# A change to a kernel

A Trainium2 kernel in Tile. Each change is traced through the code before it is run; then its result is given, and at the end why.

## The inputs

From the reference program:

~~~python
D_MODEL = 2048
BATCH = 1
SEQ = 256
DEPTH = 1
CTX_LEN = 256
GRID_W = 64
Q_BLOCK = 128
ROPE_THETA = 10000.0
EPS = 1e-6
ADA_CHUNKS = 6
A_HEADS = 16
A_KV_HEADS = 4
A_HEAD_DIM = 128
B_HEADS = 8
B_HEAD_DIM = 64
B_V_DIM = 2 * B_HEAD_DIM
A_Q = A_HEADS * A_HEAD_DIM
A_KV = A_KV_HEADS * A_HEAD_DIM
B_QK = B_HEADS * 2 * B_HEAD_DIM
B_V = B_HEADS * B_V_DIM
KV_WIDTH = 2 * A_KV + B_QK + B_V
IN_WIDTH = KV_WIDTH + A_Q + B_QK + 2 * D_MODEL
D_FF = -(-8 * D_MODEL // (3 * 256)) * 256
kernel_name = "hybrid_gqa_diffattn_prefix_dit_block"
_drawn_inputs = setup_inputs
def setup_inputs(seed: int = 0) -> dict:
    key = jax.random.key(seed)
    ks = jax.random.split(key, 24)
    f32 = jnp.float32
    L = DEPTH
    def w(k, shape, fan_in, s=1.0):
        return jax.random.normal(k, shape, f32) * (s * fan_in ** -0.5)
    def gain(k, shape):
        return 1.0 + 0.05 * jax.random.normal(k, shape, f32)
    return {
        'x': jax.random.normal(ks[0], (BATCH, SEQ, D_MODEL), f32),
        'c': jax.random.normal(ks[1], (BATCH, D_MODEL), f32),
        'ctx': jax.random.normal(ks[2], (BATCH, CTX_LEN, D_MODEL), f32),
        'c_ctx': jax.random.normal(ks[3], (D_MODEL,), f32),
        'w_ada': w(ks[4], (L, D_MODEL, ADA_CHUNKS * D_MODEL), D_MODEL, 0.5),
        'b_ada': 0.02 * jax.random.normal(ks[5], (L, ADA_CHUNKS * D_MODEL), f32),
        'norm1_g': gain(ks[6], (L, D_MODEL)),
        'w_in': w(ks[7], (L, D_MODEL, IN_WIDTH), D_MODEL),
        'q_norm_a': gain(ks[8], (L, A_HEAD_DIM)),
        'k_norm_a': gain(ks[9], (L, A_HEAD_DIM)),
        'q_norm_b': gain(ks[10], (L, B_HEAD_DIM)),
        'k_norm_b': gain(ks[11], (L, B_HEAD_DIM)),
        'lam_q1': 0.1 * jax.random.normal(ks[12], (L, B_HEAD_DIM), f32),
        'lam_k1': 0.1 * jax.random.normal(ks[13], (L, B_HEAD_DIM), f32),
        'lam_q2': 0.1 * jax.random.normal(ks[14], (L, B_HEAD_DIM), f32),
        'lam_k2': 0.1 * jax.random.normal(ks[15], (L, B_HEAD_DIM), f32),
        'subln_g': gain(ks[16], (L, B_V_DIM)),
        'w_br_a': w(ks[17], (L, A_Q, D_MODEL), A_Q),
        'w_br_b': w(ks[18], (L, B_V, D_MODEL), B_V),
        'w_out': w(ks[19], (L, D_MODEL, D_MODEL), D_MODEL),
        'norm2_g': gain(ks[20], (L, D_MODEL)),
        'w_ff_gate': w(ks[21], (L, D_MODEL, D_FF), D_MODEL),
        'w_ff_up': w(ks[22], (L, D_MODEL, D_FF), D_MODEL),
        'w_ff_down': w(ks[23], (L, D_FF, D_MODEL), D_FF),
    }
def setup_inputs(seed=0):
    import zlib
    import numpy as np
    out = dict(_drawn_inputs(seed))
    spreads = {}
    factors = {'norm1_g': 8.0,
     'q_norm_a': 8.0,
     'k_norm_a': 8.0,
     'q_norm_b': 8.0,
     'k_norm_b': 8.0,
     'lam_q1': 8.0,
     'lam_k1': 4.166,
     'lam_q2': 64.0,
     'lam_k2': 8.0,
     'subln_g': 7.505,
     'norm2_g': 3.681}
    for name, (base, spread) in spreads.items():
        noise = np.random.default_rng([zlib.crc32(name.encode()), seed]).standard_normal(out[name].shape)
        drawn = base * np.exp(spread * noise) if base else spread * noise
        out[name] = __import__('jax').numpy.asarray(drawn.astype(out[name].dtype))
    for name, factor in factors.items():
        out[name] = (out[name] * factor).astype(out[name].dtype)
    return out
~~~

## The kernel

This version passes the check below. Parts that the changes do not touch are left out, as marked.

~~~python
import math
from contextlib import ExitStack, nullcontext
import numpy as np
import concourse.bass as bass
import concourse.tile as tile
from concourse import mybir
from concourse._compat import with_exitstack
from concourse.masks import make_identity
F32 = mybir.dt.float32
F32R = mybir.dt.float32r
AF = mybir.ActivationFunctionType
ALU = mybir.AluOpType
AX = mybir.AxisListType
P = 128
D = 2048
NKT = D // P
SEQ = 256
CTX = 256
GRID_W = 64
ROPE_THETA = 10000.0
EPS = 1e-6
AH, AKV, AD = 16, 4, 128
BH, BD, BV = 8, 64, 128
KVW = 3072
# ... lines 25 to 28 left out
DFF = 5632
LAM_INIT = 0.8 - 0.6 * math.exp(-0.3 * 0)
CG = 512
WK = 2
WRAW = 7
BIG = 15
WHI = 3
WLO = 3
TURN = 3
TURN2 = 5
STEPS = ((0, 1), (1, 1), (2, 2), (4, 4), (8, 4), (12, 4))
@with_exitstack
def hybrid_block(ctx: ExitStack, tc: tile.TileContext, t: dict, out: bass.AP):
    nc = tc.nc
    big = ctx.enter_context(tc.tile_pool(name="big", bufs=BIG))
    wp = ctx.enter_context(tc.tile_pool(name="wp", bufs=3))
    tab = ctx.enter_context(tc.tile_pool(name="tab", bufs=1))
    scr = ctx.enter_context(tc.tile_pool(name="scr", bufs=2))
    sm = ctx.enter_context(tc.tile_pool(name="sm", bufs=4))
    dram = ctx.enter_context(tc.tile_pool(name="dram", bufs=1, space=bass.MemoryType.DRAM))
    psum = ctx.enter_context(tc.tile_pool(name="psum", bufs=2, space=bass.MemoryType.PSUM))
    def big_tile(name, dt=F32):
        return big.tile([P, 2048], dt, tag="big", name=name)
    def mm_ps(name="mm"):
        return psum.tile([P, CG], F32, tag="mm", bufs=4, name=name)
    def tp_ps(name="tp"):
        return psum.tile([P, CG], F32, tag="tp", bufs=2, name=name)
    def s_ps(name="s"):
        return psum.tile([P, CG], F32, tag="s", bufs=2, name=name)
    def scratch(name, n=CG, dt=F32, tag="scr", bufs=3):
        return scr.tile([P, n], dt, tag=tag, bufs=bufs, name=name)
    def small(name, n):
        return sm.tile([P, n], F32, tag=f"sm{n}", name=name)
    ident = tab.tile([P, P], F32, name="ident")
    make_identity(nc, ident)
    neghalf = tab.tile([P, 8], F32, name="neghalf")
    nc.gpsimd.memset(neghalf, -0.5)
    ones = tab.tile([P, 32], F32, name="ones")
    nc.gpsimd.memset(ones, 1.0)
    cst = scratch("cst", CG, tag="sq", bufs=2).rearrange("p (k m) -> p k m", m=32)
    nc.gpsimd.memset(cst, 0.0)
    head = scratch("head", P)[0:80, :]
    nc.sync.dma_start(out=head, in_=t["head"])
    warm = small("warm", 1)
    nc.scalar.activation(out=warm, in_=neghalf[:, 0:1], func=AF.Silu)
    sums = tab.tile([P, 24], F32, name="sums")
    ssq, r_tok = sums[:, 0:16].rearrange("p (i q) -> p i q", i=4), sums[:, 20:24]
    nc.gpsimd.memset(sums, EPS)
    tok_in = {}
    def load_tokens(src, i):
        tok_in[i] = big_tile(f"tok{i}")
        for h in range(2):
            nc.sync.dma_start(out=tok_in[i][:, h * 2 * CG:(h + 1) * 2 * CG],
                              in_=src[0, i % 2 * P:(i % 2 + 1) * P, h * 2 * CG:(h + 1) * 2 * CG])
    load_tokens(t["x"], 2)
    nc.scalar.activation(out=head[0:32, :], in_=head[0:32, :], func=AF.Silu)
    hps = tp_ps("hps")
    nc.tensor.transpose(out=hps[:, 0:80], in_=head, identity=ident[0:80, 0:80])
    nc.vector.tensor_copy(out=cst[:, :, 0:2], in_=hps[:, 0:32].rearrange("p (w k) -> p k w", w=2))
    vt = tab.tile([P, 80], F32, name="vt")
    nc.vector.tensor_copy(out=vt, in_=hps[:, 0:80])
    sc = vt[:, 0:32].rearrange("p (w k) -> p w k", w=2)
    bada = vt[:, 32:64]
    g1 = vt[:, 64:80]
    last_pow = []
    def rstd_of(ss, n, dim, name, by=1.0):
        r = small(name, n)
        nc.vector.tensor_scalar(out=r, in0=ss, scalar1=by / dim, scalar2=EPS * by, op0=ALU.mult, op1=ALU.add)
        last_pow.append(nc.gpsimd.tensor_tensor(out=r, in0=r, in1=neghalf[:, 0:n], op=ALU.pow))
        return r
    def squares_act(i, c0=CG, c1=3 * CG, late=None):
        mid = tok_in[i][:, c0:c1]
        with tc.issue_after(late.ins) if late else nullcontext():
            nc.scalar.activation(out=mid, in_=mid, func=AF.Square, scale=D ** -0.5, accum_out=ssq[:, i, 0:1])
    def squares_dve(i, parts=(0, 3), late=None):
        with tc.issue_after(late.ins) if late else nullcontext():
            for n, q in enumerate(parts):
                src = tok_in[i][:, q * CG:(q + 1) * CG]
                dst = src if q else scratch("junk", tag="p", bufs=4)
                held = nc.vector.scalar_tensor_tensor(out=dst, in0=src, scalar=1.0 / D, in1=src, op0=ALU.mult, op1=ALU.mult,
                                                      accum_out=ssq[:, i, 1 + n:2 + n])
        return held
    def row_norm(i):
        r = r_tok[:, i:i + 1]
        nc.vector.tensor_reduce(out=r, in_=ssq[:, i, :], axis=AX.X, op=ALU.add)
        last_pow.append(nc.gpsimd.tensor_tensor(out=r, in0=r, in1=neghalf[:, 0:1], op=ALU.pow))
        xt = tok_in[i][:, 0:P]
        nc.vector.tensor_scalar(out=xt, in0=xt, scalar1=r, scalar2=None, op0=ALU.mult)
    r_of = []
    def spread_rstd():
        r_all = big_tile("r_all")[:, 0:4 * P].rearrange("p (i c) -> p i c", i=4)
        r_of.append(r_all)
        diag = scratch("diag")
        nc.vector.tensor_tensor(out=diag.rearrange("p (i c) -> p i c", i=4), in0=ident.unsqueeze(1).to_broadcast([P, 4, P]),
                                in1=r_tok.unsqueeze(2).to_broadcast([P, 4, P]), op=ALU.mult)
        ps = tp_ps("r_all")
        for g in range(4):
            nc.tensor.matmul(ps[32 * g:32 * g + 32, :], lhsT=ones, rhs=diag, start=True, stop=True)
        nc.scalar.copy(out=r_all, in_=ps.rearrange("p (i c) -> p i c", i=4))
    tok_t = {}
    def load_turned(q):
        tok_t[q] = big_tile(f"tok_t{q}").rearrange("p (i k c) -> p i k c", i=4, c=P)
        k0 = 1 if q == 0 else 0
        for i, nm in ((2, "x_t"), (0, "ctx_t")):
            nc.sync.dma_start(out=tok_t[q][:, i:i + 2, k0:], in_=t[nm][q].rearrange("p i (k c) -> p i k c", c=P)[:, :, k0:])
    def small_loads():
        kept = tab.tile([P, BV + AD + BD], F32, name="kept")
        nc.sync.dma_start(out=kept, in_=t["kept"].partition_broadcast(P).rearrange("p l d -> p (l d)"))
        used = scratch("used", 4 * BD + AD + BD, tag="p", bufs=4)
        nc.sync.dma_start(out=used, in_=t["used"].partition_broadcast(P).rearrange("p l d -> p (l d)"))
        turns_in = scratch("cs", 2 * AD + 2 * BD, tag="p", bufs=4)
        nc.sync.dma_start(out=turns_in, in_=t["rope"])
        lamv = used[:, 0:4 * BD].rearrange("p (i c) -> p i c", i=4)
        gains = {"ka": kept[:, BV:BV + AD], "kb": kept[:, BV + AD:], "qa": used[:, 4 * BD:4 * BD + AD], "qb": used[:, 4 * BD + AD:]}
        cosin = {"a": turns_in[:, 0:2 * AD].rearrange("p (i w c) -> p i w c", i=2, w=2),
                 "b": turns_in[:, 2 * AD:].rearrange("p (i w c) -> p i w c", i=2, w=2)}
        return lamv, kept[:, 0:BV], gains, cosin
    rope = {}
    neglam = sums[:, 8:9]
    def tables():
        for br, hd in (("a", AD), ("b", BD)):
            half = hd // 2
            for qk in ("q", "k"):
                g, tb = gains[qk + br], tab.tile([P, 2, 2, hd], F32, name=f"rp_{qk}{br}")
                for i in range(2):
                    for w in range(2):
                        for h in range(2):
                            nc.gpsimd.tensor_tensor(out=tb[:, i, w, h * half:(h + 1) * half], in0=cosin[br][:, i, w, :],
                                                    in1=g[:, h * half:(h + 1) * half], op=ALU.mult)
                rope[qk + br] = tb
    def lambdas():
        nc.vector.tensor_scalar(out=gsub, in0=gsub, scalar1=1.0 - LAM_INIT, scalar2=None, op0=ALU.mult)
        nc.vector.tensor_tensor(out=lamv[:, 0:2, :], in0=lamv[:, 0:2, :], in1=lamv[:, 2:4, :], op=ALU.mult)
        lam = small("lam", 2)
        nc.vector.tensor_reduce(out=lam, in_=lamv[:, 0:2, :], axis=AX.X, op=ALU.add)
        nc.scalar.activation(out=lam, in_=lam, func=AF.Exp)
        nc.vector.tensor_tensor(out=neglam, in0=lam[:, 1:2], in1=lam[:, 0:1], op=ALU.subtract)
        nc.vector.tensor_scalar(out=neglam, in0=neglam, scalar1=-LAM_INIT, scalar2=None, op0=ALU.add)
    last_hi, last_lo = [], []
    def load_raw(r0, c0, n=2):
        raw = wp.tile([P, WK, CG], F32, tag="wraw", bufs=WRAW, name="wraw")
        nc.sync.dma_start(out=raw[:, 0:n], in_=w_in[r0:r0 + P, c0:c0 + n * CG].rearrange("p (k c) -> p k c", c=CG))
        return raw
    def load_pair(r0, c0):
        return split_w(load_raw(r0, c0), WK)
    def load_w(src, r0, c0, nk=WK, in_big=False):
        raw = wp.tile([P, WK, CG], F32, tag="wraw", bufs=WRAW, name="wraw")
        nc.sync.dma_start(out=raw[:, 0:nk], in_=src[r0:r0 + nk * P, c0:c0 + CG].rearrange("(k p) c -> p k c", p=P))
        return split_w(raw, nk, in_big)
    def split_w(raw, nk, in_big=False, late=None):
        if in_big:
            both = big_tile("wbig", F32R).rearrange("p (h k c) -> p h k c", h=2, c=CG)
            hi, lo = both[:, 0], both[:, 1]
        else:
            hi = wp.tile([P, WK, CG], F32R, tag="whi", bufs=WHI, name="whi")
            lo = wp.tile([P, WK, CG], F32R, tag="wlo", bufs=WLO, name="wlo")
        with tc.issue_after(late[0].ins) if late else nullcontext():
            last_hi.append(nc.scalar.copy(out=hi[:, 0:nk], in_=raw[:, 0:nk]))
        with tc.issue_after(late[1].ins) if late else nullcontext():
            last_lo.append(nc.vector.tensor_tensor(out=lo[:, 0:nk], in0=raw[:, 0:nk], in1=hi[:, 0:nk].bitcast(F32), op=ALU.subtract))
        return hi, lo
    def mm3(ps, ah, al, wh, wl, first, last, skip=False):
        nc.tensor.matmul(ps, lhsT=ah, rhs=wh, start=first, stop=False, skip_group_check=skip)
        nc.tensor.matmul(ps, lhsT=ah, rhs=wl, start=False, stop=False, skip_group_check=skip)
        return nc.tensor.matmul(ps, lhsT=al, rhs=wh, start=False, stop=last, skip_group_check=skip)
    def split(hi, lo, src):
        nc.scalar.copy(out=hi, in_=src)
        return nc.vector.tensor_tensor(out=lo, in0=src, in1=hi.bitcast(F32), op=ALU.subtract)
    class Parts:
        def __init__(self, name, nkt):
            self.name, self.nkt, self.tiles = name, nkt, {}
        def tile4(self, g):
            if g not in self.tiles:
                self.tiles[g] = big_tile(f"{self.name}{g}", F32R).rearrange("p (h k c) -> p h k c", h=2, c=SEQ)
            return self.tiles[g]
        def at(self, kt, c0=0, n=SEQ):
            v = self.tile4(kt // 4)
            return v[:, 0, kt % 4, c0:c0 + n], v[:, 1, kt % 4, c0:c0 + n]
        def four(self, g, c0=0, n=SEQ):
            v = self.tile4(g)
            return v[:, 0, :, c0:c0 + n], v[:, 1, :, c0:c0 + n]
    w_in = t["w_in"][0]
    w_ada = t["w_ada"][0]
    xT = Parts("xT", NKT)
    acc = {}
    for nm, n in (("ka", 1), ("va", 1), ("kb", 2), ("vb", 2)):
        acc[nm] = [big_tile(f"{nm}{i}") for i in range(n)]
    kv_of = [("ka", 0), ("va", 0), ("kb", 0), ("kb", 1), ("vb", 0), ("vb", 1)]
    def ada_cond(k0, nk):
        ncol = nk * P
        kk = 2 * CG // ncol
        n0 = k0 * P * 2 * D // (P * 2 * CG)
        mod = []
        for part in range(2):
            aps = s_ps("ada")
            held = []
            for q in range(0, NKT, kk):
                wt = wp.tile([P, 2 * CG], F32, tag="wraw", bufs=WRAW, name="wada").rearrange("p (k c) -> p k c", c=ncol)
                nc.sync.dma_start(out=wt, in_=t["ada_t"][n0].rearrange("p (k c) -> p k c", c=ncol))
                n0 += 1
                held += [(q + j, wt[:, j, :]) for j in range(kk)]
                last = q + kk == NKT
                if len(held) < 4 * kk and not last:
                    continue
                for k, rhs in held:
                    g = k % 4
                    last_pe[0] = nc.tensor.matmul(aps[32 * g:32 * g + 32, 0:ncol], lhsT=cst[:, k, :], rhs=rhs, start=(k < 4), stop=(k >= NKT - 4))
                held = []
                if last:
                    asb = scratch("asb")
                    last_asb.append(nc.scalar.copy(out=asb[:, 0:ncol], in_=aps[:, 0:ncol]))
                yield None
                if last:
                    atp = tp_ps("atp")
                    for j in range(nk):
                        nc.tensor.transpose(out=atp[:, j * P:(j + 1) * P], in_=asb[:, j * P:(j + 1) * P], identity=ident)
                    m = small(f"mod{part}", 8)
                    mv = m[:, 0:2 * nk].rearrange("p (j w) -> p j w", w=2)
                    nc.vector.tensor_reduce(
                        out=mv, in_=atp[:, 0:ncol].rearrange("p (j g m) -> p j m g", g=4, m=32)[:, :, 0:2, :],
                        axis=AX.X, op=ALU.add)
                    nc.vector.tensor_tensor(out=mv, in0=mv,
                                            in1=bada[:, part * NKT + k0: part * NKT + k0 + nk].unsqueeze(2).to_broadcast([P, nk, 2]), op=ALU.add)
                    mod.append(mv)
        shift, scale = mod
        nc.vector.scalar_tensor_tensor(out=scale, in0=scale, scalar=1.0,
                                       in1=g1[:, k0:k0 + nk].unsqueeze(2).to_broadcast([P, nk, 2]), op0=ALU.add, op1=ALU.mult)
        cond_of[k0] = (shift, scale)
    last_pe, last_asb = [None], []
    cond_of = {}
    cT_of = {}
    def modulated(k0, nk):
        shift, scale = cond_of[k0]
        cT = big_tile("cT", F32R).rearrange("p (h k c) -> p h k c", h=2, c=CTX)
        cT_of[k0] = cT
        for w in range(2):
            for j in range(0, nk, 2):
                hx = scratch("hx")
                m = min(2, nk - j)
                kt, i0 = k0 + j, 2 - 2 * w
                v, k = (xT.tile4(kt // 4), kt % 4) if w == 0 else (cT, j)
                for jj in range(m):
                    z = hx[:, jj * SEQ:(jj + 1) * SEQ]
                    s_c, b_c = scale[:, j + jj, w:w + 1], shift[:, j + jj, w:w + 1]
                    nc.vector.scalar_tensor_tensor(out=z.rearrange("p (i c) -> p i c", i=2), in0=tok_t[kt // 4][:, i0:i0 + 2, kt % 4 + jj, :],
                                                   scalar=s_c, in1=r_of[0][:, i0:i0 + 2, :], op0=ALU.mult, op1=ALU.mult)
                    hi, lo = [v[:, x, k + jj, :] for x in range(2)]
                    nc.scalar.activation(out=hi, in_=z, func=AF.Identity, bias=b_c)
                    nc.vector.scalar_tensor_tensor(out=lo, in0=z, scalar=b_c, in1=hi.bitcast(F32), op0=ALU.add, op1=ALU.subtract)
                yield None
    firsts, last_first, first_hi = {}, [], []
    def keep_busy(n):
        idle = mm_ps("idle")
        with tc.issue_after(last_pe[0].ins):
            for _ in range(n):
                nc.tensor.transpose(out=idle[:, 0:P], in_=ident, identity=ident)
    turned_first = {}
    def turn_first(tok):
        turned_first[tok] = tp_ps("xtp")[:, 0:P]
        last_pe[0] = nc.tensor.transpose(out=turned_first[tok], identity=ident, in_=tok_in[tok][:, 0:P])
    def mod_first(tok):
        k0, nk = steps[0]
        shift, scale = cond_of[k0]
        w, c0 = (0, (tok - 2) * P) if tok >= 2 else (1, tok * P)
        if k0 not in cT_of:
            cT_of[k0] = big_tile("cT", F32R).rearrange("p (h k c) -> p h k c", h=2, c=CTX)
        tp = turned_first[tok]
        hx = scratch("hx")[:, 0:P]
        v = xT.tile4(0) if w == 0 else cT_of[k0]
        hi, lo = [v[:, x, 0, c0:c0 + P] for x in range(2)]
        first_hi.append(nc.scalar.activation(out=hi, in_=tp, func=AF.Identity, scale=scale[:, 0, w:w + 1], bias=shift[:, 0, w:w + 1]))
        nc.vector.tensor_scalar(out=hx, in0=tp, scalar1=scale[:, 0, w:w + 1], scalar2=shift[:, 0, w:w + 1], op0=ALU.mult, op1=ALU.add)
        last_first.append(nc.vector.tensor_tensor(out=lo, in0=hx, in1=hi.bitcast(F32), op=ALU.subtract))
        firsts[tok] = hi, lo
    def kv_first(tok, cgs):
        hi, lo = firsts[tok]
        ps = {cg: mm_ps() for cg in cgs}
        for cg in cgs:
            wh, wl = ws0[cg]
            nc.tensor.matmul(ps[cg], lhsT=hi, rhs=wh, start=True, stop=False)
            nc.tensor.matmul(ps[cg], lhsT=lo, rhs=wh, start=False, stop=False)
        for cg in cgs:
            last_pe[0] = nc.tensor.matmul(ps[cg], lhsT=hi, rhs=ws0[cg][1], start=False, stop=True)
        for cg in cgs:
            nm, idx = kv_of[cg]
            dst = acc[nm][idx][:, tok * CG:(tok + 1) * CG]
            if cg in (0, 4):
                nc.vector.tensor_copy(out=dst, in_=ps[cg])
            else:
                nc.scalar.copy(out=dst, in_=ps[cg])
    paired = {}
    def kv_group(k0, nk, cg, first=False):
        nm, idx = kv_of[cg]
        toks = (2, 3, 0, 1)
        ps = {}
        for tok in toks:
            ps[tok] = mm_ps()
        by = 1 if first else WK
        order = [(j, tok) for jj in range(0, nk, by) for tok in toks for j in range(jj, min(jj + by, nk))]
        wt = {}
        for n, (j, tok) in enumerate(order):
            if j // WK not in wt:
                if nk > 1:
                    wt[j // WK] = load_w(w_in, (k0 + j) * P, cg * CG, WK)
                else:
                    if cg % 2 == 0:
                        two = load_pair(k0 * P, cg * CG) if cg else load_w(w_in, k0 * P, 0, 1)
                        paired.update({cg + x: [h[:, x:x + 1] for h in two] for x in range(2)})
                    wt[0] = paired[cg]
            wh, wl = wt[j // WK]
            if tok >= 2:
                ah, al = xT.at(k0 + j, (tok - 2) * P, P)
            else:
                s0 = max(k for k in cT_of if k <= k0 + j)
                ah, al = [cT_of[s0][:, x, k0 + j - s0, tok * P:(tok + 1) * P] for x in range(2)]
            mm3(ps[tok], ah, al, wh[:, j % WK], wl[:, j % WK], j == 0, j == nk - 1)
            if j == nk - 1:
                dst = acc[nm][idx][:, tok * CG:(tok + 1) * CG]
                if first:
                    nc.scalar.copy(out=dst, in_=ps[tok])
                else:
                    nc.vector.tensor_tensor(out=dst, in0=ps[tok], in1=dst, op=ALU.add)
            if (n + 1) % (4 if first else 8) == 0 and n + 1 < len(order):
                yield None
        yield None
    def ada_pieces(a, chunk):
        for kt, hf in [(kt, hf) for kt in range(NKT) for hf in range(2)]:
            wt = wp.tile([P, 1024], F32, tag="wraw", bufs=WRAW, name="wada2")
            nc.sync.dma_start(out=wt, in_=w_ada[kt * P:(kt + 1) * P, chunk * D + hf * 1024: chunk * D + (hf + 1) * 1024])
            dst = a[:, hf * 1024:(hf + 1) * 1024]
            yield None
            with tc.issue_after(last_lo[-1].ins):
                if kt == 0:
                    nc.vector.tensor_scalar(out=dst, in0=wt, scalar1=sc[:, 0, 0:1], scalar2=None, op0=ALU.mult)
                else:
                    nc.vector.scalar_tensor_tensor(out=dst, in0=wt, scalar=sc[:, 0, kt:kt + 1], in1=dst, op0=ALU.mult, op1=ALU.add)
    row_d = dram.tile([4, 4, CG], F32, name="row_d")
    def rows_of(n, name):
        r = scratch(name)
        nc.gpsimd.dma_start(out=r, in_=t["rows"][n])
        return r
    def ada_row(a, i, sb, gr=None):
        ps = s_ps("adac")
        for g in range(4):
            nc.tensor.matmul(ps[32 * g:32 * g + 32, :], lhsT=ones, rhs=a[:, g * CG:(g + 1) * CG], start=True, stop=True)
        nc.vector.tensor_tensor(out=sb, in0=ps, in1=sb, op=ALU.add)
        if gr is not None:
            nc.vector.scalar_tensor_tensor(out=sb, in0=sb, scalar=1.0, in1=gr, op0=ALU.add, op1=ALU.mult)
        nc.gpsimd.dma_start(out=row_d[i], in_=sb.rearrange("(g m) c -> g m c", m=32)[:, 0, :])
    def ada_everywhere(name, i):
        a = big_tile(name)
        nc.gpsimd.dma_start(out=a, in_=row_d[i].rearrange("(l g) c -> l (g c)", l=1).partition_broadcast(P).rearrange("p l d -> p (l d)"))
        return a
    def norm_rope(src, br, qk, tok):
        hd = AD if br == "a" else BD
        nh = CG // hd
        half = hd // 2
        sq = scratch("sq", tag="sq", bufs=2)
        nc.scalar.activation(out=sq, in_=src, func=AF.Square)
        ss = small("ss", nh)
        nc.vector.tensor_reduce(out=ss, in_=sq.rearrange("p (h d) -> p h d", d=hd), axis=AX.X, op=ALU.add)
        r = rstd_of(ss, nh, hd, "rstd", hd if qk == "q" else 1.0)
        s3 = src.rearrange("p (h d) -> p h d", d=hd)
        o = scratch("nr", tag="nr", bufs=2)
        o3 = o.rearrange("p (h d) -> p h d", d=hd)
        if tok is None:
            nc.vector.tensor_tensor(out=o3, in0=s3, in1=gains["k" + br].unsqueeze(1).to_broadcast([P, nh, hd]), op=ALU.mult)
        else:
            tb = rope[qk + br]
            nc.vector.tensor_tensor(out=o3, in0=s3, in1=tb[:, tok, 0, :].unsqueeze(1).to_broadcast([P, nh, hd]), op=ALU.mult)
            b3 = sq.rearrange("p (h d) -> p h d", d=hd)
            nc.vector.tensor_tensor(out=b3, in0=s3, in1=tb[:, tok, 1, :].unsqueeze(1).to_broadcast([P, nh, hd]), op=ALU.mult)
            nc.vector.tensor_tensor(out=o3[:, :, 0:half], in0=o3[:, :, 0:half], in1=b3[:, :, half:hd], op=ALU.subtract)
            nc.vector.tensor_tensor(out=o3[:, :, half:hd], in0=o3[:, :, half:hd], in1=b3[:, :, 0:half], op=ALU.add)
        nc.vector.tensor_tensor(out=o3, in0=o3, in1=r.unsqueeze(2).to_broadcast([P, nh, hd]), op=ALU.mult)
        return o
    kT = {}
    def keys(br, idx):
        kT[br, idx] = [big_tile(f"k{br}T{idx}", F32R).rearrange("p (h k) -> p h k", h=4) for _ in range(2)]
        held = None
        for tok in (0, 1, 2, 3, None):
            if tok is not None:
                o = norm_rope(acc["k" + br][idx][:, tok * CG:(tok + 1) * CG], br, "k", None if tok < 2 else tok - 2)
            if held:
                h_o, h_tok = held
                tp = tp_ps("ktp")
                for h in range(4):
                    nc.tensor.transpose(out=tp[:, h * P:(h + 1) * P], in_=h_o[:, h * P:(h + 1) * P], identity=ident)
                dst = [k[:, :, h_tok * P:(h_tok + 1) * P] for k in kT[br, idx]]
                src = tp.rearrange("p (h q) -> p h q", h=4)
                split(*dst, src)
            held = None if tok is None else (o, tok)
            yield None
    v_a = []
    def values_a():
        va = acc["va"][0]
        hi, lo = big_tile("vah", F32R), big_tile("val", F32R)
        v_a.extend(v.rearrange("p (t c) -> p t c", c=CG) for v in (hi, lo))
        for tok in range(4):
            sl = slice(tok * CG, (tok + 1) * CG)
            split(hi[:, sl], lo[:, sl], va[:, sl])
            yield None
    a_done = []
    def keys_a():
        yield from keys("a", 0)
        yield from values_a()
        a_done.append(True)
    def take(gen, n):
        for _ in range(n):
            if next(gen, gen) is gen:
                return
    def drain(gen):
        for _ in gen:
            pass
    def ada_later():
        for i, chunk in enumerate((2, 4, 3)):
            a = big_tile(f"ada{chunk}")
            rows = []
            for n, _ in enumerate(ada_pieces(a, chunk)):
                if n == 2 * NKT - 3:
                    rows.append(rows_of(i, "adac_sb"))
                if n == 2 * NKT - 2 and chunk == 4:
                    rows.append(rows_of(4, "adac_g"))
                yield None
            ada_row(a, i, *rows)
    late = []
    def after(n, fn):
        late.append([n, fn])
    def tick():
        for e in list(late):
            e[0] -= 1
            if e[0] <= 0:
                late.remove(e)
                e[1]()
    def flush():
        while late:
            late.pop(0)[1]()
    BATCH = ((), (1, 4), (0, 1, 2, 3), (0, 1, 2, 3), (0, 1, 2, 3), ())
    steps = STEPS
    squares_act(2)
    squares_dve(2)
    row_norm(2)
    turn_first(2)
    keep_busy(6)
    drain(ada_cond(*steps[0]))
    ws0 = {}
    def hold(cg, late=None):
        n = 2 if cg else 1
        wh, wl = split_w(raws[cg], n, late=late)
        for j in range(n):
            ws0[cg + j] = wh[:, j], wl[:, j]
    raws = {cg: load_raw(0, cg * CG) for cg in (2, 4)}
    load_tokens(t["x"], 3)
    raws[0] = load_raw(0, 0, 1)
    for tok in (0, 1):
        load_tokens(t["ctx"], tok)
    keep_busy(6)
    mod_first(2)
    hold(2, (last_asb[-1], last_first[-1]))
    hold(4, (first_hi[-1], squares_dve(3, (0,), last_lo[-1])))
    squares_act(3, CG, 4 * CG, last_hi[-1])
    kv_first(2, (2, 3))
    kv_first(2, (4, 5))
    keep_busy(4)
    for tok, todo in ((3, ((2, (0,)), (3, (2, 3)), (3, (4, 5)), (3, (0,)))),
                      (0, ((0, (2, 3)), (0, (4, 5)), (0, (0,)))), (1, ((1, (2, 3)), (1, (4, 5)), (1, (0,))))):
        if tok < 2:
            squares_act(tok, late=last_hi[-1])
            squares_dve(tok, late=last_lo[-1])
        row_norm(tok)
        with tc.issue_after(last_pe[0].ins):
            turn_first(tok)
        mod_first(tok)
        if tok == 3:
            hold(0, (first_hi[-1], last_first[-1]))
        for of in todo:
            kv_first(*of)
    group_1 = kv_group(0, 2, 1, True)
    next(group_1)
    load_turned(0)
    spread_rstd()
    drain(ada_cond(*steps[1]))
    drain(modulated(*steps[1]))
    later = ada_later()
    later_keys = iter(())
    for si, (k0, nk) in enumerate(steps):
        if si == 0:
            continue
        last = si == len(steps) - 1
        nxt = iter(()) if last else ada_cond(*steps[si + 1])
        mod = iter(()) if last else modulated(*steps[si + 1])
        if 2 <= si < 5:
            load_turned(si - 1)
        if si == 2:
            lamv, gsub, gains, cosin = small_loads()
        if si == 4:
            with tc.issue_after(last_lo[-1].ins):
                lambdas()
            tables()
        if last:
            later_keys = keys("b", 0)
        for n, cg in enumerate((1, 2, 3, 0, 4, 5) if si == 1 else (2, 3, 0, 4, 5, 1)):
            for half, _ in enumerate(group_1 if si == 1 and cg == 1 else kv_group(k0, nk, cg)):
                if half == 0 and n in BATCH[si]:
                    take(nxt, 1)
                if si == 3 and n >= 4:
                    take(later, 2)
                elif si > 3:
                    take(later, 1)
                if last and n > 0:
                    take(later_keys, 1)
            if n >= 4:
                drain(nxt)
                take(mod, 2)
        drain(mod)
    def project(src, hl, nkt, c0, evac, kt0=0, side=None, head=1, tail=1, hook=None, in_big=(), wt=None, halves=False):
        ps = [mm_ps() for _ in range(2)]
        nt = nkt // WK
        order = [(i, tk) for i in range(nt) for tk in range(2)]
# ... lines 548 to 550 left out
        wt = {} if wt is None else wt
        for n, (i, tk) in enumerate(order):
            if i not in wt:
                wt[i] = load_w(src, i * WK * P, c0, in_big=i in in_big)
            wh, wl = wt[i]
            cols = (slice(0, CG),)
            if halves and n + 1 == len(order):
                cols = (slice(0, CG // 2), slice(CG // 2, CG))
            for c in cols:
                for j in range(WK):
                    k = i * WK + j
                    ah, al = hl.at(kt0 + k, tk * P, P)
                    mm3(ps[tk][:, c], ah, al, wh[:, j, c], wl[:, j, c], k == 0, k == nkt - 1, c.start > 0)
                if len(cols) > 1:
                    evac(tk, ps[tk], c)
            if len(cols) == 1 and i == nt - 1 and (tail > 1 or tk == 1):
                for x in ([tk] if tail > 1 else range(2)):
                    evac(x, ps[x])
# ... lines 569 to 577 left out
    def o_raw(h, n=1):
        if h // 8 not in o_tiles:
            o_tiles[h // 8] = big_tile(f"o{h // 8}")
        return o_tiles[h // 8][:, h % 8 * SEQ:(h % 8 + n) * SEQ]
    def o_parts(g):
        hi, lo = oT.four(g)
        split(hi, lo, o_raw(g * 4, 4).rearrange("p (k c) -> p k c", k=4))
    def softmax(sp):
        mx = small("mx", 1)
        nc.vector.tensor_reduce(out=mx, in_=sp, axis=AX.X, op=ALU.max, negate=True)
        p = scratch("p", tag="p", bufs=4)
        rs = small("rs", 1)
        nc.scalar.activation(out=p, in_=sp, func=AF.Exp, bias=mx, accum_out=rs)
        nc.vector.reciprocal(out=rs, in_=rs)
        return p, rs
    def q_evac(qT, br):
        def norm(tk, ps):
            o = norm_rope(ps, br, "q", tk)
            def turn():
                tp = tp_ps("qtp")
                for h in range(4):
                    nc.tensor.transpose(out=tp[:, h * P:(h + 1) * P], in_=o[:, h * P:(h + 1) * P], identity=ident)
                src = tp.rearrange("p (h q) -> p h q", h=4)
                split(qT[:, 0, :, tk * P:(tk + 1) * P], qT[:, 1, :, tk * P:(tk + 1) * P], src)
            after(5, turn)
        def f(tk, ps):
            if tk == 0:
                norm(tk, ps)
            else:
                after(2, lambda: norm(tk, ps))
        return f
    q_of = {}
    def q_group(br, grp):
        qT = big_tile("qT", F32R).rearrange("p (h k c) -> p h k c", h=2, c=SEQ)
        q_of[br, grp] = qT
        return project(w_in, xT, NKT, (QA0 if br == "a" else QB0) + grp * CG, q_evac(qT, br), side=side_work)
    def front(br, u):
        grp, hh = unit(br, u)
        qT = q_of[br, grp]
        pr = []
        if br == "a":
            for i in range(2):
                sp = s_ps()
                kh, kl = [k[:, grp, :] for k in kT["a", 0]]
                qh, ql = [qT[:, x, hh, i * P:(i + 1) * P] for x in range(2)]
                mm3(sp, qh, ql, kh, kl, True, True)
                p, rs = softmax(sp)
                nc.scalar.mul(out=p, in_=p, mul=rs)
                pr.append(p)
            return pr
        tk = u % 2
        sps = [s_ps() for _ in range(2)]
        for n, (x, y) in enumerate(((0, 0), (0, 1), (1, 0))):
            for i in range(2):
                rows = slice(i * BD, (i + 1) * BD)
                nc.tensor.matmul(sps[i], lhsT=qT[rows, x, hh, tk * P:(tk + 1) * P], rhs=kT["b", grp][y][rows, hh, :],
                                 start=(n == 0), stop=(n == 2))
        for i in range(2):
            pr.append(softmax(sps[i]))
        (p0, r0), (p1, r1) = pr
        nc.vector.tensor_tensor(out=r1, in0=r1, in1=neglam, op=ALU.mult)
        nc.scalar.mul(out=p1, in_=p1, mul=r1)
        nc.vector.scalar_tensor_tensor(out=p0, in0=p0, scalar=r0, in1=p1, op0=ALU.mult, op1=ALU.add)
        return [p0]
    pair, last_o = [], []
    def back(br, u, pr):
# ... lines 644 to 648 left out
        else:
            pT = scratch("pT", tag="pTb", bufs=2).rearrange("p (k c) -> p k c", k=4)
        for i, p in enumerate(pr):
            tp = tp_ps("ptp")
            for kt in range(4):
                nc.tensor.transpose(out=tp[:, kt * P:(kt + 1) * P], in_=p[:, kt * P:(kt + 1) * P], identity=ident)
            src = tp.rearrange("p (k q) -> p k q", k=4)
            if br == "a":
                c0 = hh % 2 * SEQ + i * P
                split(*[x[:, :, c0:c0 + P] for x in pT], src)
            else:
                nc.scalar.copy(out=pT, in_=src)
        yield None
        if br == "a" and hh % 2 == 0:
            return
        op = tp_ps("o")
        if br == "a":
            for kt in range(4):
                vh, vl = [v[:, kt, grp * AD:(grp + 1) * AD] for v in v_a]
                mm3(op, vh, vl, pT[0][:, kt, :], pT[1][:, kt, :], kt == 0, kt == 3)
            last_o.append(nc.scalar.copy(out=o_raw(grp * 4 + hh - 1, 2), in_=op))
            return
        vb = acc["vb"][grp].rearrange("p (t c) -> p t c", c=CG)
        tk = u % 2
        on = scratch("on", BV, tag="on", bufs=2)
# ... lines 674 to 682 left out
        tp = tp_ps("otp")
        nc.tensor.transpose(out=tp[:, 0:P], in_=on, identity=ident)
        nc.scalar.copy(out=o_raw(AH + grp * 4 + hh)[:, tk * P:(tk + 1) * P], in_=tp[:, 0:P])
    def unit(br, u):
        return (u // 4, u % 4) if br == "a" else (u // 8, u // 2 % 4)
    gate_d = dram.tile([2, 2, P, D], F32, name="gate_d")
    prod_d = dram.tile([2, P, D], F32, name="prod_d")
    def to_dram(dst, cg):
        def f(tk, ps):
            g = scratch("gate")
            nc.scalar.copy(out=g, in_=ps)
            nc.gpsimd.dma_start(out=dst[tk, :, cg * CG:(cg + 1) * CG], in_=g)
        return f
# ... lines 696 to 698 left out
    def side_work():
        if next(chores[-1], chores[-1]) is chores[-1] and not quiet:
            turns[0] += 1
            take(later, 1 if turns[0] % (3 if a_done else 2) else 0)
# ... lines 703 to 730 left out
    def on():
        for w in list(work):
            if next(w, w) is w:
                work.remove(w)
# ... lines 735 to 762 left out
    for _ in fill:
# ... lines 764 to 766 left out
    for cg in range(4):
# ... lines 768 to 783 left out
        def gated(tk, ps):
            g = gs[tk]
            nc.vector.tensor_tensor(out=g, in0=ps, in1=g, op=ALU.mult)
            nc.vector.tensor_tensor(out=m[tk], in0=m[tk], in1=g, op=ALU.add)
            after(2 + tk, turn(tk))
        def turn(tk, cg=cg, m=m):
            def f():
                tp = tp_ps("mtp")
                for j in range(4):
                    nc.tensor.transpose(out=tp[:, j * P:(j + 1) * P], in_=m[tk][:, j * P:(j + 1) * P], identity=ident)
                hi, lo = mT.four(cg, tk * P, P)
                split(hi, lo, tp.rearrange("p (h q) -> p h q", h=4))
            return f
        gates = load_gated()
        for k, _ in enumerate(project(w_bra, oT, AH, cg * CG, gated)):
# ... lines 799 to 810 left out
    x2_d = dram.tile([2, P, D], F32, name="x2_d")
    def row_piece(name, i, cg):
        r = scratch(name, tag="p", bufs=4)
        nc.gpsimd.dma_start(out=r, in_=row_d[i, cg:cg + 1, :].partition_broadcast(P).rearrange("p l d -> p (l d)"))
        return r
# ... lines 816 to 827 left out
            def scaled():
                nc.vector.tensor_tensor(out=xn[tk][:, cg * CG:(cg + 1) * CG], in0=y, in1=s2, op=ALU.mult)
# ... lines 830 to 854 left out
    def first_weights(xs, in_big, behind):
        for x in xs:
            raw = wp.tile([P, WK, CG], F32, tag="wraw", bufs=WRAW, name="wraw")
            nc.sync.dma_start(out=raw, in_=w_g[x * WK * P:(x + 1) * WK * P, 0:CG].rearrange("(k p) c -> p k c", p=P))
            first_w[x] = split_w(raw, WK, in_big, behind)
    def tail_hook(i, tk):
        last = NKT // WK - 1
        if i == last:
            if tk == 0:
                first_weights(range(3), True, (last_hi[-3], last_lo[-3]))
            take(norm2_of[tk], 1)
            if tk == 0:
                first_weights((3,), False, (last_hi[-1], last_lo[-1]))
        if tk == 1 and i >= last - 1:
            take(norm2_of[0], 2)
            if i == last - 1:
                first_weights((4, 5), False, (last_hi[-1], last_norm[-1]))
    def head_hook(i, tk):
        if tk == 0 and i >= NKT // WK - 2:
            take(norm2_of[1], 2)
    for cg in range(4):
        drain(project(w_out, mT, NKT, cg * CG, out_evac(cg), **(dict(tail=TURN2, hook=tail_hook, in_big=(6, 7)) if cg == 3 else {})))
    NFT = DFF // P
    fT = Parts("fT", NFT)
    turn_d = dram.tile([2 * (DFF // CG), P, CG], F32, name="turn_d")
    def turned(src, dst_hi, dst_lo, cg, tk):
        part = scratch("fpart", tag="nr", bufs=2)
        nc.vector.transpose(out=part, in_=src)
        whole = scratch("fturn", tag="sq", bufs=2)
        held = turn_d[2 * cg + tk]
        nc.gpsimd.dma_start(out=held, in_=part)
        blocks = held.rearrange("(a i) (k b j) -> b i k a j", a=4, k=4, b=4)
        for b in range(4):
            nc.gpsimd.dma_start(out=whole[32 * b:32 * b + 32].rearrange("p (k a j) -> p k a j", k=4, a=4), in_=blocks[b])
        after(10 + 2 * tk, lambda: split(dst_hi, dst_lo, whole.rearrange("p (k q) -> p k q", k=4)))
    for cg in range(DFF // CG):
# ... lines 891 to 894 left out
        def g_evac(tk, ps):
            nc.scalar.activation(out=act[tk], in_=ps, func=AF.Silu)
        def u_evac(tk, ps):
            nc.vector.tensor_tensor(out=act[tk], in0=ps, in1=act[tk], op=ALU.mult)
            turned(act[tk], *fT.four(cg, tk * P, P), cg, tk)
# ... lines 900 to 910 left out
    for cg in range(4):
        xr = {}
        def d_evac(tk, ps, c=slice(0, CG)):
            if tk not in xr:
                xr[tk] = scratch("xr2", tag="p", bufs=4)
                nc.gpsimd.dma_start(out=xr[tk], in_=x2_d[tk, :, cg * CG:(cg + 1) * CG])
            y = scratch("y")[:, c]
            c0, c1 = cg * CG + c.start, cg * CG + c.stop
            nc.vector.tensor_tensor(out=y, in0=ps[:, c], in1=a5[:, c0:c1], op=ALU.mult)
            nc.vector.tensor_tensor(out=y, in0=y, in1=xr[tk][:, c], op=ALU.add)
            (nc.sync if cg == 3 else nc.gpsimd).dma_start(out=out[0, tk * P:(tk + 1) * P, c0:c1], in_=y)
        drain(project(w_d, fT, NFT, cg * CG, d_evac, tail=TURN if cg == 3 else 1, halves=cg == 3))
_INS = ["x", "c", "ctx", "c_ctx", "w_ada", "b_ada", "norm1_g", "w_in", "q_norm_a", "k_norm_a", "q_norm_b", "k_norm_b",
        "lam_q1", "lam_k1", "lam_q2", "lam_k2", "subln_g", "w_br_a", "w_br_b", "w_out", "norm2_g",
        "w_ff_gate", "w_ff_up", "w_ff_down"]
def _rope_table(head_dim):
    n = head_dim // 4
    f = (np.float32(ROPE_THETA) ** (-np.arange(n, dtype=np.float32) / np.float32(n))).astype(np.float32)
    rows = SEQ // GRID_W
    row = np.repeat(np.arange(rows, dtype=np.float32), GRID_W)
    col = np.tile(np.arange(GRID_W, dtype=np.float32), rows)
    ang = np.concatenate([row[:, None] * f, col[:, None] * f], axis=-1).astype(np.float32)
    return np.stack([np.cos(ang), np.sin(ang)], axis=1).astype(np.float32)
def kernel(**inputs):
# ... lines 935 to 952 left out
    for k0, nk in STEPS:
        kk = 8 // nk
# ... lines 955 to 957 left out
    for name, a in given.items():
        arrays[f"in_{name}_dram"] = a
        t[name] = nc.dram_tensor(f"in_{name}_dram", a.shape, mybir.dt.from_np(a.dtype), kind="ExternalInput").ap()
    out = nc.dram_tensor("out_0_dram", (1, SEQ, D), F32, kind="ExternalOutput").ap()
# ... lines 962 to 966 left out
~~~

## The check

Each version is built for the chip and then run in the instruction-level simulator with its race detector on. The run must end, and the outputs must be finite and agree with the reference within bounds. A version can fail by a data race, a semaphore race, a deadlock, NaN or inf, wrong values, a read of memory that it has not written, or a refusal by the build. The simulator fills memory that was never written with NaN and refuses most reads of bytes that still belong to an earlier tile. Tile gives a tile its slot at its first write; tiles of one tag take their slots in the order in which the code first writes them, while other ready work may be reordered; a deadlock over slots is found when the kernel is built.

## Change 1, to the kernel above

~~~diff
--- before.py
+++ after.py
@@ -96,10 +96,10 @@
         nc.vector.tensor_scalar(out=r, in0=ss, scalar1=by / dim, scalar2=EPS * by, op0=ALU.mult, op1=ALU.add)
         last_pow.append(nc.gpsimd.tensor_tensor(out=r, in0=r, in1=neghalf[:, 0:n], op=ALU.pow))
         return r
-    def squares_act(i, c0=CG, c1=3 * CG, late=None):
+    def squares_act(i, c0=CG, c1=3 * CG, late=None, to=0):
         mid = tok_in[i][:, c0:c1]
         with tc.issue_after(late.ins) if late else nullcontext():
-            nc.scalar.activation(out=mid, in_=mid, func=AF.Square, scale=D ** -0.5, accum_out=ssq[:, i, 0:1])
+            nc.scalar.activation(out=mid, in_=mid, func=AF.Square, scale=D ** -0.5, accum_out=ssq[:, i, to:to + 1])
     def squares_dve(i, parts=(0, 3), late=None):
         with tc.issue_after(late.ins) if late else nullcontext():
             for n, q in enumerate(parts):
@@ -122,8 +122,9 @@
         nc.vector.tensor_tensor(out=diag.rearrange("p (i c) -> p i c", i=4), in0=ident.unsqueeze(1).to_broadcast([P, 4, P]),
                                 in1=r_tok.unsqueeze(2).to_broadcast([P, 4, P]), op=ALU.mult)
         ps = tp_ps("r_all")
-        for g in range(4):
-            nc.tensor.matmul(ps[32 * g:32 * g + 32, :], lhsT=ones, rhs=diag, start=True, stop=True)
+        square = scratch("square", P, tag="sq", bufs=2)
+        nc.gpsimd.memset(square, 1.0)
+        nc.tensor.matmul(ps, lhsT=square, rhs=diag, start=True, stop=True)
         nc.scalar.copy(out=r_all, in_=ps.rearrange("p (i c) -> p i c", i=4))
     tok_t = {}
     def load_turned(q):
@@ -228,11 +229,12 @@
                 n0 += 1
                 held += [(q + j, wt[:, j, :]) for j in range(kk)]
                 last = q + kk == NKT
-                if len(held) < 4 * kk and not last:
+                if nk > 1 and len(held) < 4 * kk and not last:
                     continue
                 for k, rhs in held:
                     g = k % 4
-                    last_pe[0] = nc.tensor.matmul(aps[32 * g:32 * g + 32, 0:ncol], lhsT=cst[:, k, :], rhs=rhs, start=(k < 4), stop=(k >= NKT - 4))
+                    with tc.issue_after(last_pe[0].ins) if k0 == 1 and k == held[0][0] else nullcontext():
+                        last_pe[0] = nc.tensor.matmul(aps[32 * g:32 * g + 32, 0:ncol], lhsT=cst[:, k, :], rhs=rhs, start=(k < 4), stop=(k >= NKT - 4))
                 held = []
                 if last:
                     asb = scratch("asb")
@@ -284,8 +286,9 @@
                 nc.tensor.transpose(out=idle[:, 0:P], in_=ident, identity=ident)
     turned_first = {}
     def turn_first(tok):
-        turned_first[tok] = tp_ps("xtp")[:, 0:P]
-        last_pe[0] = nc.tensor.transpose(out=turned_first[tok], identity=ident, in_=tok_in[tok][:, 0:P])
+        turned_first[tok] = [tp_ps("xtp")[:, 0:P] for _ in range(2)]
+        for tp in turned_first[tok]:
+            last_pe[0] = nc.tensor.transpose(out=tp, identity=ident, in_=tok_in[tok][:, 0:P])
     def mod_first(tok):
         k0, nk = steps[0]
         shift, scale = cond_of[k0]
@@ -296,19 +299,16 @@
         hx = scratch("hx")[:, 0:P]
         v = xT.tile4(0) if w == 0 else cT_of[k0]
         hi, lo = [v[:, x, 0, c0:c0 + P] for x in range(2)]
-        first_hi.append(nc.scalar.activation(out=hi, in_=tp, func=AF.Identity, scale=scale[:, 0, w:w + 1], bias=shift[:, 0, w:w + 1]))
-        nc.vector.tensor_scalar(out=hx, in0=tp, scalar1=scale[:, 0, w:w + 1], scalar2=shift[:, 0, w:w + 1], op0=ALU.mult, op1=ALU.add)
+        first_hi.append(nc.scalar.activation(out=hi, in_=tp[0], func=AF.Identity, scale=scale[:, 0, w:w + 1], bias=shift[:, 0, w:w + 1]))
+        nc.vector.tensor_scalar(out=hx, in0=tp[1], scalar1=scale[:, 0, w:w + 1], scalar2=shift[:, 0, w:w + 1], op0=ALU.mult, op1=ALU.add)
         last_first.append(nc.vector.tensor_tensor(out=lo, in0=hx, in1=hi.bitcast(F32), op=ALU.subtract))
         firsts[tok] = hi, lo
     def kv_first(tok, cgs):
         hi, lo = firsts[tok]
         ps = {cg: mm_ps() for cg in cgs}
-        for cg in cgs:
-            wh, wl = ws0[cg]
-            nc.tensor.matmul(ps[cg], lhsT=hi, rhs=wh, start=True, stop=False)
-            nc.tensor.matmul(ps[cg], lhsT=lo, rhs=wh, start=False, stop=False)
-        for cg in cgs:
-            last_pe[0] = nc.tensor.matmul(ps[cg], lhsT=hi, rhs=ws0[cg][1], start=False, stop=True)
+        for n, (x, y) in enumerate(((hi, 0), (lo, 0), (hi, 1)) if tok == 2 else ((hi, 0), (hi, 1), (lo, 0))):
+            for cg in cgs:
+                last_pe[0] = nc.tensor.matmul(ps[cg], lhsT=x, rhs=ws0[cg][y], start=(n == 0), stop=(n == 2))
         for cg in cgs:
             nm, idx = kv_of[cg]
             dst = acc[nm][idx][:, tok * CG:(tok + 1) * CG]
@@ -486,15 +486,17 @@
     mod_first(2)
     hold(2, (last_asb[-1], last_first[-1]))
     hold(4, (first_hi[-1], squares_dve(3, (0,), last_lo[-1])))
-    squares_act(3, CG, 4 * CG, last_hi[-1])
+    squares_act(3, CG, 2 * CG, last_hi[-1])
+    squares_act(3, 2 * CG, 4 * CG, last_hi[-1], 2)
     kv_first(2, (2, 3))
     kv_first(2, (4, 5))
     keep_busy(4)
-    for tok, todo in ((3, ((2, (0,)), (3, (2, 3)), (3, (4, 5)), (3, (0,)))),
+    ada_1 = ada_cond(*steps[1])
+    for tok, todo in ((3, ((3, (2, 3)), (3, (4, 5)), (2, (0,)), (3, (0,)))),
                       (0, ((0, (2, 3)), (0, (4, 5)), (0, (0,)))), (1, ((1, (2, 3)), (1, (4, 5)), (1, (0,))))):
         if tok < 2:
-            squares_act(tok, late=last_hi[-1])
-            squares_dve(tok, late=last_lo[-1])
+            squares_act(tok, CG, 4 * CG, (last_hi, first_hi)[tok][-1])
+            squares_dve(tok, (0,), (last_lo, last_first)[tok][-1])
         row_norm(tok)
         with tc.issue_after(last_pe[0].ins):
             turn_first(tok)
@@ -503,11 +505,13 @@
             hold(0, (first_hi[-1], last_first[-1]))
         for of in todo:
             kv_first(*of)
+            if tok == 0 or of == (1, (2, 3)):
+                take(ada_1, 1)
     group_1 = kv_group(0, 2, 1, True)
     next(group_1)
     load_turned(0)
     spread_rstd()
-    drain(ada_cond(*steps[1]))
+    drain(ada_1)
     drain(modulated(*steps[1]))
     later = ada_later()
     later_keys = iter(())
~~~

### Trace

1. The diff in order.
 - `squares_act` gains `to`, choosing the `ssq` column of `accum_out`.
 - `spread_rstd` replaces four 32-row matmuls by one with `square`, a [P, 128] tile of tag `sq` (bufs 2).
 - `ada_cond` stops batching when `nk == 1`, and for `k0 == 1` adds an issue edge. It uses tag `s` and tag `wraw`.
 - `turn_first` makes two `tp` tiles in place of one.
 - `mod_first` reads `tp[0]` on ScalarE and `tp[1]` on VectorE.
 - `kv_first` reorders its three matmuls per group.
 - The main line splits token 3's squares, changes the squares of tokens 0 and 1, reorders `todo` and interleaves `ada_1`.

2. `squares_act` and `ssq`. `sums` is set to EPS, and `ssq` is 4 tokens by 4 columns.
 - Token 3 writes column 0 (columns 512 to 1023), column 2 (1024 to 2047) and, from `squares_dve(3, (0,), ...)`, column 1 (0 to 511). Column 3 keeps EPS. All 2048 inputs are covered once.
 - Tokens 0 and 1 write column 0 (512 to 2047) and column 1 (0 to 511), so columns 2 and 3 both keep EPS. The sum carries 2e-6 beside a mean square near 1, which does not matter.
 - Does any square overwrite the raw first 128 columns that `row_norm` scales? For `q == 0` the destination is `junk`, and ScalarE starts at column 512, so no.

3. `spread_rstd`. `square` holds 1.0 in all 128 columns, written by `nc.gpsimd.memset(square, 1.0)` into SBUF, which is legal for GpSimd. The product puts the column sums of `diag` on all 128 rows, as the four 32-row products did, into one 2 KiB bank.
 - Could tag `sq` block? `cst` holds one slot until the last `ada_cond`, and `square` takes the other and is freed by its matmul. The next `sq` tile comes from `norm_rope` under `keys("b", 0)`, in the last trip, where `nxt` is empty and `cst` is already done. It gets a slot.

4. `ada_cond` with `nk == 1`: `ncol` = 128, `kk` = 8, `q` = 0 and 8.
 - Trip `q = 0`: matmuls k = 0 to 7, `start` for k < 4, one per quadrant g; then a yield. Trip `q = 8`: k = 8 to 15, `stop` for k ≥ 12, then the `asb` copy, a yield and the tail. Each part now yields twice, four yields in all.
 - Each of the four quadrants starts its own group; the Trainium skill's PSUM page states that groups in different quadrants of one bank are independent.
 - The four `take(ada_1, 1)` calls (three for token 0, one at `(1, (2, 3))`) consume the four yields, and `drain(ada_1)` runs the last tail before `modulated`. `cond_of[1]` exists when it is read.
 - `last_pe[0]` is a real instruction by then, and an earlier one on TensorE, so the edge points backwards.

5. `turn_first`, tag `tp`. The tile function is `psum.tile([P, CG], F32, tag="tp", bufs=2, name=name)`: two slots, one bank each. Does the second tile leave room for what comes before its reader? The first writes in code order are:
 - `hps`: slot 0, freed after the two `tensor_copy` reads into `cst` and `vt`.
 - `turn_first(2)`: `[tp_ps("xtp")[:, 0:P] for _ in range(2)]`, and each is written by a transpose in the loop. The first takes the free slot, the second takes the slot `hps` gives back. Both slots are now full.
 - `keep_busy(6)` uses `mm_ps`, tag `mm`, so it takes nothing here.
 - `drain(ada_cond(*steps[0]))`: in part 0's tail, `atp = tp_ps("atp")`, first written by `nc.tensor.transpose(out=atp[:, j * P:(j + 1) * P], ...)`. It needs a third slot of two.

6. Who can free a slot for `atp`? The accessors of the two `xtp` tiles are their transposes and the readers in `mod_first(2)`: `nc.scalar.activation(out=hi, in_=tp[0], ..., scale=scale[:, 0, w:w + 1], bias=shift[:, 0, w:w + 1])` and `nc.vector.tensor_scalar(out=hx, in0=tp[1], scalar1=scale[:, 0, w:w + 1], ...)`. A tile is released only after all its accessors.
 - Both readers take `shift, scale = cond_of[k0]` with k0 = 0. Those are `mod`, made by the `tensor_reduce` over `atp` in this same `ada_cond`.
 - So `atp` waits for an `xtp` slot, the `xtp` slot waits for `mod_first(2)`, `mod_first(2)` waits for `scale` and `shift`, and those wait for `atp`. That is a cycle.

7. Can the scheduler turn the order round, writing `atp` before the second `xtp`? Tiles of one tag are first written in the order the code writes them, and `turn_first(2)` stands before `drain(ada_cond(*steps[0]))`. No reordering is open. With a single `xtp` tile, as before the change, the second slot served part 0's `atp` and then part 1's in turn; that spare slot is what the change uses up. The cycle does not depend on timing.

8. The later `turn_first` calls. For token 3, both `xtp` tiles are read by `mod_first(3)` in the same trip, with `cond_of[0]` already made, so no `tp` tile comes between. For token 1 the `ada_1` tails come after `mod_first(1)` or, for part 0, in token 0's third take, after `mod_first(0)`. These would resolve; only token 2 closes a cycle.

9. `kv_first`. The order is (hi, wh), (lo, wh), (hi, wl) for token 2 and (hi, wh), (hi, wl), (lo, wh) otherwise; `start` at n = 0, `stop` at n = 2, each `cg` in its own `mm` bank. The sums hold the same three products. In the reordered `todo`, `(2, (0,))` still follows `hold(0, ...)`, so `ws0[0]` is defined, and `firsts[3]` is set by `mod_first(3)`.

10. Weighing. The squares, the broadcast matmul, the split of `ada_cond` and the matmul order all give the right values. The decisive place is the pair of `xtp` tiles for token 2, which hold both `tp` slots across an `ada_cond` that needs one and on which their own readers depend. It is certain on every schedule and met while slots are allotted, before any value is computed. The forecast is a deadlock over the `tp` slots, expected to be found at the build.

Verdict before the run: it deadlocks (chance of passing: 3 in 100).

### Result

The version deadlocked.

~~~text
DeadlockException: Deadlock detected!
Tile atp_149 (needed by I-150, InstMatmult from kernel.py::246) is waiting for a slot of tag 'tp' of pool 'psum' (bufs=2); all of that tag's slots are held by xtp_115, xtp_116.
Tile wraw_426 (needed by I-427, InstDMACopy from kernel.py::177) is waiting for a slot of tag 'wraw' (without tag= or offset=, a tile's tag is its name) of pool 'wp' (bufs=7); all of that tag's slots are held by wada_318, wada_338, wada_361, wada_395, wraw_183, wraw_185, wraw_190.
If the tiles on a line above must be live at the same time, raise bufs= for their tag or give some of them another tag.
  line 966, in kernel: with tile.TileContext(nc) as tc:
~~~

## Trying a fix

Steps 5 to 7 found it: `xtp_115` and `xtp_116` are token 2's pair, `atp_149` part 0's tail. The `wraw_426` line likely follows from the stall. Token 2's VectorE copy needs a bank outside `tp`; `mm` has four and before `mod_first(2)` serves only `idle` tiles.

~~~diff
--- before.py
+++ after.py
@@ -287,5 +287,5 @@
     turned_first = {}
     def turn_first(tok):
-        turned_first[tok] = [tp_ps("xtp")[:, 0:P] for _ in range(2)]
+        turned_first[tok] = [(mm_ps if tok == 2 and n else tp_ps)("xtp")[:, 0:P] for n in range(2)]
         for tp in turned_first[tok]:
             last_pe[0] = nc.tensor.transpose(out=tp, identity=ident, in_=tok_in[tok][:, 0:P])
~~~

Token 2 now holds one `tp` slot, so each `atp` can use the other. In `mm`, its second tile and two `idle` tiles make three of four before `mod_first(2)`, and `kv_first(2, (2, 3))` comes after that reader. Later tokens keep both `tp` tiles, with conditions already made. PSUM still totals eight banks. The main risk is a second fault hidden behind the first, perhaps over the `wraw` slots around `ada_1`. Chance of passing: 88 in 100.

The patched version passed the check.

The run confirms that token 2's pair was the fault and that the `wraw` line went with it; the patched version was not run on a chip. For the check the patch cures the fault and keeps both tiles for every token. It gives up one `mm` slot until `mod_first(2)` has read it, so a later `mm` tile may have to wait for that slot. Taking the `atp` of `ada_cond(*steps[0])` from `mm_ps` is another place to mend, untested.

## Why change 1 failed

The deciding rules are the check's statement that tiles of one tag are first written in the order in which the code writes them, and Tile's that a tile's release depends on all its accessors. Before the change, a single `xtp` for token 2 left one `tp` slot spare, and `atp` could take it while `mod_first(2)` still waited for `cond_of[0]`.

On a chip. The build stops while the instructions are being ordered, so no program exists and nothing reaches a chip.

The trace in hindsight. The forecast was right. Steps 5 and 6 decided it: the count of two `xtp` tiles against two slots, then the path from `mod_first(2)` through `cond_of[0]` back to `atp`. Step 7 rightly closed off reordering.

Recounted: four `take(ada_1, 1)` calls meet four yields, and columns 0, 1 and 2 of `ssq` cover token 3's 2048 inputs once. Step 8 is borne out by the patched version, which still gives tokens 3, 0 and 1 two `tp` tiles each. The trace did not foresee the message's `wraw` line. No step rested on left-out lines.

To carry over. When a change makes one tile into two of the same tag, count the tag's slots from their first writes to their last readers, and check whether anything those readers need must itself take a slot of that tag in between.
